# A change to a kernel

A Trainium2 kernel in raw Bass. Each change is traced through the code before it is run; then its result is given, and at the end why.

## The inputs

From the reference program:

~~~python
D_MODEL = 1024
BATCH = 1
SEQ = 256
DEPTH = 2
N_MIXERS = 2
N_A = (DEPTH + 1) // N_MIXERS
N_B = DEPTH // N_MIXERS
S5_WIDTH = D_MODEL
S5_GROUP = 16
S5_GROUPS = S5_WIDTH // S5_GROUP
S5_STATE = 64
S5_CHUNK = 128
S5_DT_MIN = 1e-3
S5_DT_MAX = 1e-1
N_HEADS = 8
HEAD_DIM = D_MODEL // N_HEADS
ATTN_WIDTH = N_HEADS * HEAD_DIM
MOBA_BLOCK = 256
MOBA_TOPK = 3
Q_BLOCK = 128
ROPE_THETA = 500000.0
ROT_DIM = HEAD_DIM // 4
D_FF = 2816
MACARON_WEIGHT = 0.5
EPS = 1e-6
GRID_W = 64
HEAD_DIM_2 = 64
ROPE_THETA_2 = 10000.0
NEG_INF = -1e30
A_HEADS = 8
A_KV_HEADS = 2
B_HEADS = 8
B_BRANCHES = ((128, 1), (512, 4), (2048, 16))
NUM_BUCKETS = 32
REL_MAX_DISTANCE = 1024
C_HEADS = 16
C_Q_RANK = 256
C_KV_RANK = 128
C_NOPE_DIM = 64
C_ROPE_DIM = 32
C_V_DIM = 64
D_FF_2 = 4 * D_MODEL
A_Q_W = A_HEADS * HEAD_DIM_2
A_KV_W = A_KV_HEADS * HEAD_DIM_2
B_W = B_HEADS * HEAD_DIM_2
AB_IN_W = A_Q_W + 2 * A_KV_W + 3 * B_W
AB_OUT_IN = A_Q_W + B_W
C_QK_DIM = C_NOPE_DIM + C_ROPE_DIM
def setup_inputs(seed=0):
    out = dict(first_inputs(seed))
    for name, value in second_inputs(seed + 1).items():
        if name != "x":
            out[name + "_2"] = value
    return out
def setup_inputs(seed=0):
    import zlib
    import numpy as np
    out = dict(_drawn_inputs(seed))
    spreads = {}
    factors = {'ffn_norm': 3.06,
     'mix_norm': 4.856,
     's5_a_re': 8.0,
     'moba_q_norm': 8.0,
     'moba_k_norm': 8.0,
     'norm_mix_g_2': 7.587,
     'norm_mlp_g_2': 2.716,
     'a_q_norm_g_2': 8.0,
     'a_k_norm_g_2': 8.0,
     'rel_bias_2': 3.854,
     'c_q_norm_g_2': 8.0,
     'c_kv_norm_g_2': 8.0,
     'final_norm_g_2': 2.713}
    for name, (base, spread) in spreads.items():
        noise = np.random.default_rng([zlib.crc32(name.encode()), seed]).standard_normal(out[name].shape)
        drawn = base * np.exp(spread * noise) if base else spread * noise
        out[name] = __import__('jax').numpy.asarray(drawn.astype(out[name].dtype))
    for name, factor in factors.items():
        out[name] = (out[name] * factor).astype(out[name].dtype)
    return out
~~~

## The kernel

This version passes the check below. Parts that the changes do not touch are left out, as marked.

~~~python
from contextlib import ExitStack
import numpy as np
import concourse.bass as bass
from concourse import mybir
ALU = mybir.AluOpType
ACT = mybir.ActivationFunctionType
AX = mybir.AxisListType
F32 = mybir.dt.float32
F32R = mybir.dt.float32r
BF16 = mybir.dt.bfloat16
P = 128
T = 256
TT = T // P
D = 1024
KT = D // P
CH = 2048
EPS = 1e-6
NSLOT = 3
NROW = 3
FFN_IT = 2816 // (2 * P)
MLP_IT = 4096 // (2 * P)
BODY = 6
NP_S5 = 32
NC = T // 2
NEG = -1e30
AB_ORDER = (0, 3, 1, 4, 2, 5, 6, 7, 8)
PI = 3.1415925
STAGES = [("ffn0", 3 * FFN_IT), ("s5", 12), ("ffn1", 3 * FFN_IT), ("ffn2", 3 * FFN_IT), ("moba", 16),
          ("ffn3", 3 * FFN_IT), ("ab", 13), ("mlp0", 2 * MLP_IT), ("mla", 9), ("mlp1", 2 * MLP_IT)]
FIRST = {}
N_CHUNKS = 0
# ... lines 32 to 34 left out
NORM_OF = {name: k for k, (name, _) in enumerate(STAGES)}
BEFORE = {}
# ... lines 37 to 42 left out
N_NORMS = len(STAGES) + 1
C_GAIN = 0
C_SD = C_GAIN + N_NORMS * KT
C_A = C_SD + KT
C_ID = C_A + 3 * NP_S5
C_RM = C_ID + P
C_RC = C_RM + 2 * TT * 16
C_RA = C_RC + 2 * TT * 16
C_END = C_RA + 2 * TT * 32
G_MQ, G_MK, G_AQ, G_AK, G_CQ, G_CKV, G_END = 0, 128, 256, 320, 384, 640, 768
def build(nc, wstream, xT, params, tgain, s5b, s5c, causal, onehot, logn, relb, out, scratch):
    ctx = ExitStack()
    sems = {}
    def S(name):
        if name not in sems:
            sems[name] = ctx.enter_context(nc.semaphore(name))
        return sems[name]
    at = [16512]
    def sb(name, shape, dt=F32, where=None):
        size = (2 if dt == BF16 else 4) * int(np.prod(shape[1:]))
        off = at[0] if where is None else where
        if where is None:
            at[0] += (size + 31) // 32 * 32
        return nc.alloc_sbuf_tensor_at(name, shape, dt, offset=off)
    with ctx:
        raw = sb("raw", [P, NSLOT, CH])
        whi = sb("whi", [P, NSLOT, CH], F32R)
        wlo = sb("wlo", [P, NSLOT, CH], F32R)
        h = sb("h", [P, KT, T])
        at[0] += 448
        xhi = sb("xhi", [P, KT, T], F32R)
        xlo = sb("xlo", [P, KT, T], F32R)
        gs = sb("gs", [P, 2, T])
        us = sb("us", [P, 2, T])
        at[0] += 32
        hid_at = at[0]
        hhi = sb("hhi", [P, 2, 2, T], F32R)
        hlo = sb("hlo", [P, 2, 2, T], F32R)
        sq_at = at[0]
        sq = sb("sq", [P, KT, T])
        hhi2 = sb("hhi2", [P, 2, T], F32R, where=sq_at + 4096)
        hlo2 = sb("hlo2", [P, 2, T], F32R, where=sq_at + 6144)
        par = sb("par", [P, C_END])
        ones = sb("ones", [P, P])
        power = sb("power", [P, 3])
        rstd = sb("rstd", [P, T])
        rtok = sb("rtok", [P, TT])
        base_r = at[0]
        Ec = sb("Ec", [P, NP_S5, NC])
        Es = sb("Es", [P, NP_S5, NC])
        BT = sb("BT", [P, 32, P])
        CL = sb("CL", [P, 2, 2, NP_S5, 32])
        K0 = sb("K0", [P, KT, P])
        lb_at = at[0]
        LB = sb("LB", [P, 2, 2, NP_S5, 32])
        assert at[0] <= nc.sbuf_usable_end, at[0]
        bt_at = base_r + 2 * 4 * NP_S5 * NC
        etmp = sb("etmp", [P, NP_S5, 64], where=bt_at)
# ... lines 101 to 103 left out
        UNIT = 2 * 2 * NC * 4
        places = [lb_at + n * UNIT for n in range(8)] + [hid_at + n * UNIT for n in range(4)]
        t1, t2, gst, p1, p2 = [[sb(f"{name}_{b}", [P, 2, 2, NC], where=places.pop(0)) for b in range(n)]
                               for name, n in (("t1", 2), ("t2", 2), ("gst", 2), ("p1", 3), ("p2", 2))]
        assert at[0] <= nc.sbuf_usable_end, at[0]
        at[0] = base_r
        at[0] += 64
        yhi = sb("yhi", [P, KT, T], F32R)
        ylo = sb("ylo", [P, KT, T], F32R)
        qT_at = at[0]
        qT = sb("qT", [P, 16, T])
        kT_at = at[0]
        kT = sb("kT", [P, 16, T])
        vtok = sb("vtok", [P, TT, D])
# ... lines 118 to 121 left out
        trr = [sb(f"trr{b}", [P, TT, 4]) for b in range(NROW)]
        krp = sb("krp", [P, TT, 96])
        mx = [sb(f"mx{b}", [P, TT]) for b in range(2)]
        nmx = [sb(f"nmx{b}", [P, TT]) for b in range(2)]
        rs = [sb(f"rs{b}", [P, TT]) for b in range(2)]
        rinv = [sb(f"rinv{b}", [P, TT]) for b in range(2)]
        lg_at = at[0]
        lg = [sb(f"lg{b}", [P, TT, T]) for b in range(2)]
        pm = [sb(f"pm{b}", [P, TT, T]) for b in range(2)]
        pT = [sb(f"pT{b}", [P, TT, T]) for b in range(2)]
        assert at[0] <= nc.sbuf_usable_end, at[0]
        qtok = sb("qtok", [P, TT, 8, 96], where=lg_at)
        cqhi = sb("cqhi", [P, 2, T], F32R, where=lg_at + 6144)
# ... lines 135 to 144 left out
        ps = ctx.enter_context(nc.psum_tensor("ps", [P, 8, 512], F32))
        block = ctx.enter_context(nc.Block())
        ident = par[:, C_ID:C_ID + P]
        def gain(k, j):
            return par[:, C_GAIN + k * KT + j:C_GAIN + k * KT + j + 1]
        def rope(c, n):
            v = par[:, c:c + 2 * TT * n].rearrange("p (a t n) -> p a t n", a=2, t=TT)
            return v[:, 0], v[:, 1]
        def at_iter(base, per, i):
            return base if i is None else i * per + base
        whi_b = [whi[:, s, :].rearrange("p (k m) -> p k m", k=KT) for s in range(NSLOT)]
        wlo_b = [wlo[:, s, :].rearrange("p (k m) -> p k m", k=KT) for s in range(NSLOT)]
        whi_d = [whi[:, s, :].rearrange("p (f m) -> p f m", f=2) for s in range(NSLOT)]
        wlo_d = [wlo[:, s, :].rearrange("p (f m) -> p f m", f=2) for s in range(NSLOT)]
        def hid_hi(b):
            return hhi2[:, :, :] if b == 2 else hhi[:, b, :, :]
        def hid_lo(b):
            return hlo2[:, :, :] if b == 2 else hlo[:, b, :, :]
        def bank2(b):
            return ps[:, b, :].rearrange("p (m t) -> p m t", m=2)
        def both(v):
            return v.unsqueeze(1).to_broadcast([P, 2, T])
        def half_bank(b, m):
            return ps[:, b, m * T:(m + 1) * T]
        names = ("dt", "x", "th", "k", "r", "s", "sh", "c", "mag", "lr", "li", "nr", "den", "cr", "ci",
                 "tA", "tB", "mag2", "e2c", "e2s")
        Q = {n: sm[:, i, :] for i, n in enumerate(names)}
# ... lines 172 to 174 left out
        def turn(e, g):
            return e[:, 2 * g:2 * g + 2, :].unsqueeze(2).to_broadcast([P, 2, 2, NC])
        def row(dst, W=256, norm=None, rope=None, v=None, dup=False, rev=False):
            return dict(dst=dst, W=W, norm=norm, rope=rope, v=v, dup=dup, rev=rev)
        def reversed_tiles(v):
            return v.rearrange("p m (t c) -> p (m t) c", t=TT)[:, :, ::-1]
        RM, RA, RC = (C_RM, 16), (C_RA, 32), (C_RC, 16)
        AB_ROWS = ([row(("q", 2 * q), norm=(4, 64, G_AQ), rope=(0, 4, 64, *RA)) for q in range(2)]
        + [row(("k", 0), W=128, norm=(2, 64, G_AK), rope=(0, 2, 64, *RA), v=(128, 128, 0), dup=True)]
        + [row(("q", 4 + 2 * q), rev=True) for q in range(2)] + [row(("k", 2 + 2 * q)) for q in range(2)]
        + [row(None, v=(0, 256, 128 + 256 * q)) for q in range(2)])
        TOK = {
# ... lines 187 to 199 left out
        HEADS = {
# ... lines 201 to 211 left out
        for hs in HEADS.values():
            for n, hd in enumerate(hs):
                hd["n_bias"] = sum(x["bias"] is not None for x in hs[:n])
        def n_keys(hd, t):
            return (t + 1) * P if hd["bias"] == "mask" else T
# ... lines 217 to 230 left out
        def tk_ready(st, c):
            if c["rope"]:
                return S(st + "_roped"), c["n_rope"] + 1
            if c["norm"]:
                return S(st + "_normed"), normed_upto(st, c)
            return S(st + "_tk"), 2 * c["n_dst"] + 2
        def evacuated(st, c):
            if c["v"]:
                return S(st + "_evac"), sum(x["v"] is not None for x in TOK[st][:c["q"] + 1])
            return S(st + "_tk"), 2 * c["n_dst"] + 2
        def normed_upto(st, c):
            return sum(TT * x["norm"][0] for x in TOK[st][:c["q"] + 1] if x["norm"])
        def token_major(k):
            return k < len(STAGES) and STAGES[k][0] in TOK
        def roots_upto(k):
            return sum(not token_major(n) for n in range(k + 1))
        @block.sync
        def _(sp):
            def load(n, i, slot):
                if i is not None or n >= NSLOT:
                    sp.wait_ge(S("wlo_ready"), at_iter(n - NSLOT + 1, NSLOT, i))
                src = wstream[n] if i is None else wstream[bass.ds(i * NSLOT + n, 1)].rearrange("o p c -> (o p) c")
                sp.dma_start(raw[:, slot, :], src).then_inc(S(f"raw_landed{slot}"), 16)
            load(0, None, 0)
# ... lines 255 to 269 left out
        def _(pool):
            n_chain = [0]
            def chain(ins):
                n_chain[0] += 1
                ins.then_inc(S("pool_chain"), 1)
                pool.wait_ge(S("pool_chain"), n_chain[0])
            def norm_scale(k):
                for b in range(4):
                    pool.wait_ge(S("squared"), 4 * k + b + 1)
                    if b:
                        chain(pool.tensor_tensor(sq[:, 0:2, :], sq[:, 0:2, :], sq[:, 2 * b:2 * b + 2, :], ALU.add))
                    else:
                        chain(pool.tensor_tensor(sq[:, 0, :], sq[:, 0, :], power[:, 2:3].to_broadcast([P, T]), ALU.add))
                pool.tensor_tensor(sq[:, 0, :], sq[:, 0, :], sq[:, 1, :], ALU.add).then_inc(S("ss_summed"), 1)
                if token_major(k):
                    pool.wait_ge(S("ms_copied"), [n for n in range(k + 1) if token_major(n)].index(k) + 1)
                    pool.tensor_tensor(rtok[:, :], rtok[:, :], power[:, 0:1].to_broadcast([P, TT]), ALU.pow)\
                        .then_inc(S("rtok_ready"), 1)
            def token_rows(st):
                rows = [c for c in TOK[st] if c["dst"]]
                def roots(c):
                    b = c["n_dst"] % NROW
                    hn, w, _g = c["norm"]
                    pool.wait_ge(S(st + "_sq"), c["n_norm"] + 1)
                    ms = tred[b][:, :, 0:hn]
                    chain(pool.tensor_scalar(ms, ms, 1.0 / w, EPS, ALU.mult, ALU.add))
                    pool.tensor_tensor(trr[b][:, :, 0:hn], ms,
                                       power[:, 0:1].unsqueeze(2).to_broadcast([P, TT, hn]), ALU.pow)\
                        .then_inc(S(st + "_root"), 1)
# ... lines 299 to 315 left out
                for n, c in enumerate(rows):
                    follows_norm = n > 0 and rows[n - 1]["norm"]
                    if c["norm"] and not follows_norm:
                        roots(c)
                    if n + 1 < len(rows) and c["norm"] and rows[n + 1]["norm"]:
# ... lines 321 to 323 left out
            def normalise(st):
                for s in range(len(HEADS[st])):
                    b = s % 2
                    pool.wait_ge(S(st + "_exp"), 2 * s + 2)
                    chain(pool.tensor_tensor(rinv[b][:, :], rs[b][:, :], power[:, 1:2].to_broadcast([P, TT]), ALU.pow))
                    pool.tensor_tensor(pm[b][:, :, :], pm[b][:, :, :],
                                       rinv[b][:, :].unsqueeze(2).to_broadcast([P, TT, T]), ALU.mult)\
                        .then_inc(S(st + "_pn"), 1)
            pool.memset(ones[:, :], 1.0 / D).then_inc(S("ones_set"), 1)
            pool.memset(power[:, 2:3], EPS * D / P)
            pool.memset(power[:, 1:2], -1.0)
            chain(pool.memset(power[:, 0:1], -0.5))
            norm_scale(0)
            pool.dma_start(braw[:, :, :, :], s5b.rearrange("p (r q n) -> p r q n", r=2, q=NP_S5)).then_inc(S("b_loaded"), 16)
            chain(pool.memset(LB[:, :, :, :, :], 0.0))
            chain(pool.memset(CL[:, :, :, :, :], 0.0))
# ... lines 340 to 378 left out
            def times_lambda(dst_re, dst_im, re, im, op_re, op_im):
                for dst, x, y, op in ((dst_re, re, im, op_re), (dst_im, im, re, op_im)):
                    chain(pool.tensor_tensor(dst, x, lr, ALU.mult))
                    chain(pool.tensor_tensor(tmp, y, li, ALU.mult))
                    chain(pool.tensor_tensor(dst, dst, tmp, op))
# ... lines 384 to 390 left out
            def add_turned(g):
                a, o = t1[g % 2], t2[g % 2]
                pool.wait_ge(S("s5_t"), g + 1)
                pool.tensor_tensor(a[:, :, 0, :], a[:, :, 0, :], o[:, :, 1, :], ALU.add).then_inc(S("s5_a"), 1)
                pool.tensor_tensor(a[:, :, 1, :], a[:, :, 1, :], o[:, :, 0, :], ALU.subtract).then_inc(S("s5_a"), 1)
# ... lines 396 to 437 left out
        def _(pe):
            def mm(o, l, r, first, last):
                return pe.matmul(o, l, r, start=first, stop=last, skip_group_check=True)
            def mm3(o, lhi, llo, rhi, rlo, first, last):
                mm(o, lhi, rhi, first, False)
                mm(o, lhi, rlo, False, False)
                return mm(o, llo, rhi, False, last)
            def chunk_ready(n, i):
                pe.wait_ge(S("wlo_ready"), at_iter(n + 1, BODY, i))
            def proj(n, i, bank, operand=None, wait_k=None, first_k=0, stop_k=None):
                ohi, olo = operand or (xhi, xlo)
                slot = n % NSLOT
                chunk_ready(n, i)
                for m in range(2 if stop_k is None else 1):
                    for k in range(first_k if m == 0 else 0, stop_k or KT):
                        if m == 0 and wait_k:
                            pe.wait_ge(*wait_k(k))
                        w = slice(m * P, (m + 1) * P)
                        last = mm3(half_bank(bank, m), whi_b[slot][:, k, w], wlo_b[slot][:, k, w],
                                   ohi[:, k, :], olo[:, k, :], k == 0, k == KT - 1)
                if stop_k is None:
                    last.then_inc(S("w_used"), 1)
            def proj_first(n, bank, wait_k, operand=None):
                ohi, olo = operand or (xhi, xlo)
                slot = n % NSLOT
                chunk_ready(n, None)
                for k in range(KT):
                    pe.wait_ge(*wait_k(k))
                    for m in range(2):
                        w = slice(m * P, (m + 1) * P)
                        last = mm3(half_bank(bank, m), whi_b[slot][:, k, w], wlo_b[slot][:, k, w],
                                   ohi[:, k, :], olo[:, k, :], k == 0 and m == 0, k == KT - 1)
                last.then_inc(S("w_used"), 1)
            def proj_tok(n, bank, W, wait_k=None):
                slot = n % NSLOT
                chunk_ready(n, None)
                order = [(tt, k) for k in range(KT) for tt in range(TT)] if wait_k else \
                    [(tt, k) for tt in range(TT) for k in range(KT)]
                for tt, k in order:
                    if tt == 0 and wait_k:
                        pe.wait_ge(*wait_k(k))
                    t = slice(tt * P, (tt + 1) * P)
                    last = mm3(ps[:, bank, tt * 256:tt * 256 + W], xhi[:, k, t], xlo[:, k, t],
                               whi_b[slot][:, k, 0:W], wlo_b[slot][:, k, 0:W],
                               k == 0 and (tt == 0 or not wait_k), k == KT - 1)
                last.then_inc(S("w_used"), 1)
            def x_wait(k_norm):
                return lambda k: (S("xlo_ready"), KT * k_norm + k + 1)
            def stats(k, tok=False):
                pe.wait_ge(S("ss_summed"), k + 1)
                if k == 0:
                    pe.wait_ge(S("ones_set"), 1)
                if tok:
                    for tt in range(TT):
                        last = mm(ps[:, 7, tt:tt + 1], sq[:, 0, tt * P:(tt + 1) * P], ones[:, 0:1], True, True)
                else:
                    last = mm(ps[:, 7, 0:T], ones[:, :], sq[:, 0, :], True, True)
                last.then_inc(S("ss_done"), 1)
            def down(st, n, i0, i, b, first=False, final=False):
                chunk_ready(n, i)
                slot = n % NSLOT
                per = 2 if st.startswith("ffn") else 3
                pe.wait_ge(S("hidden_lo_ready"), at_iter(BEFORE[st]["hlo"] + i0 + 1, per, i))
                for dt in range(KT):
                    for f in range(2):
                        w = slice(dt * P, (dt + 1) * P)
                        last = mm3(half_bank(dt // 2, dt % 2), whi_d[slot][:, f, w], wlo_d[slot][:, f, w],
                                   hid_hi(b)[:, f, :], hid_lo(b)[:, f, :], first and f == 0 and dt % 2 == 0,
                                   final and f == 1)
                    if final and dt % 2 == 1 and dt < KT - 1:
                        last.then_inc(S("acc_done"), 1)
                last.then_inc(S("w_used"), 1)
            def start_stage(k):
                if k == 0:
                    pe.wait_ge(S("ones_set"), 1)
                else:
                    pe.wait_ge(S("h_ready"), 4 * k)
            def ffn(st):
                F, k = FIRST[st], NORM_OF[st]
                proj_first(F, 4, x_wait(k))
                start_stage(k)
                proj(F + 1, None, 5)
                stats(k)
                def body(i):
                    for u in range(2):
                        b, n = (1 + u) % 2, F + 2 + 3 * u
                        proj(n, i, 4 + 2 * b)
                        if u == 0 and i is None:
                            pe.wait_ge(S("root_ready"), roots_upto(k))
                        proj(n + 1, i, 5 + 2 * b)
                        down(st, n + 2, u, i, u, first=u == 0 and i is None)
                body(None)
                with pe.Fori(1, (FFN_IT - 1) // 2) as i:
                    body(i)
                down(st, F + 3 * FFN_IT - 1, FFN_IT - 1, None, (FFN_IT - 1) % 2, final=True)
            def mlp(st):
                F, k = FIRST[st], NORM_OF[st]
                proj_first(F, 4, x_wait(k))
                stats(k)
                start_stage(k)
                def body(i):
                    for u in range(3):
                        n = F + 1 + 2 * u
                        proj(n, i, 4 + (1 + u) % 3)
                        down(st, n + 1, u, i, u, first=u == 0 and i is None)
                body(None)
                with pe.Fori(1, (MLP_IT - 1) // 3) as i:
                    body(i)
                down(st, F + 2 * MLP_IT - 1, MLP_IT - 1, None, (MLP_IT - 1) % 3, final=True)
            def s5():
                F, k = FIRST["s5"], NORM_OF["s5"]
                def turn_B(f):
                    if f >= 4:
                        pe.wait_ge(S("s5_bt"), f - 3)
                    r, i = f // 4, f // 2 % 2
                    for jj in range(4):
                        j = 4 * (f % 2) + jj
                        last = pe.transpose(ps[:, f % 4, jj * P:(jj + 1) * P],
                                            LB[:, r, i, 4 * j:4 * j + 4, :].rearrange("p a b -> p (a b)"), ident)
                    last.then_inc(S("s5_bT"), 1)
                proj_first(F, 4, x_wait(k))
                start_stage(k)
                pe.wait_ge(S("s5_prepared"), 1)
                pe.wait_ge(S("par_loaded"), 16)
                for f in range(4):
                    turn_B(f)
                stats(k)
                proj(F + 1, None, 5)
                for f in range(4, 8):
                    turn_B(f)
                proj(F + 2, None, 6)
                pe.wait_ge(S("s5_bt"), 5)
                for pr in range(NP_S5):
                    j, r = pr // 4, pr % 4
                    for ri in range(2):
                        last = pe.matmul(ps[32 * r:32 * r + 32, 0, 32 * j:32 * j + 32], LB[:, ri, 1, pr, :],
                                         CL[:, ri, 0, pr, :], start=ri == 0, stop=ri == 1, skip_group_check=True)
                last.then_inc(S("s5_bT"), 1)
                pe.wait_ge(S("root_ready"), roots_upto(k))
                proj(F + 3, None, 7)
                pe.wait_ge(S("s5_k0"), 4)
                pe.wait_ge(S("s5_bt"), 8)
                def drive(g):
                    if g < 3:
                        pe.wait_ge(S("s5_u"), (1, 2, 4)[g])
                    else:
                        pe.wait_ge(S("s5_t"), g - 2)
                    j = g // 2
                    for rr in range(2):
                        rows = slice(32 * (2 * (g % 2) + rr), 32 * (2 * (g % 2) + rr) + 32)
                        for ri in range(2):
                            for i in range(2):
                                last = pe.matmul(ps[:, 2 + 2 * (g % 3) + rr, ri * NC:(ri + 1) * NC],
                                                 BT[rows, 16 * ri + 8 * i + j, :], sq[rows, j, i:T:2],
                                                 start=i == 0, stop=i == 1, skip_group_check=True)
                    last.then_inc(S("s5_v"), 1)
                def read_out(g):
                    j = g // 2
                    if g % 2 == 0:
                        if j >= 2:
                            pe.wait_ge(S("s5_yd"), j - 1)
                        mm(ps[:, j % 2, 0:T:2], K0[:, j, :], sq[:, j, 0:T:2], True, False)
                    pe.wait_ge(S("s5_h"), 2 * g + 2)
                    for rr in range(2):
                        r = 2 * (g % 2) + rr
                        rows = slice(32 * r, 32 * r + 32)
                        for ri in range(2):
                            mm(ps[rows, j % 2, 2:T:2], CL[:, ri, 1, 4 * j + r, :],
                               p1[g % 3][:, rr, ri, 0:NC - 1], False, ri == 1)
                        for ri in range(2):
                            last = mm(ps[rows, j % 2, 1:T:2], CL[:, ri, 0, 4 * j + r, :],
                                      p1[g % 3][:, rr, ri, :], False, ri == 1)
                    last.then_inc(S("s5_y"), 1)
                for g in range(3):
# ... lines 612 to 617 left out
                for q in range(1, 4):
                    proj(F + 4 + q, None, 4 + q)
                proj_first(F + 8, 0, lambda k: (S("s5_ylo"), k // 2 + 1), operand=(yhi, ylo))
                for q in range(1, 4):
                    proj(F + 8 + q, None, q, operand=(yhi, ylo))
            def transposes(st, c):
                n = c["n_dst"]
                b, bank = n % NROW, 2 + n % 2
                pe.wait_ge(*tk_ready(st, c))
                if n >= 2:
                    pe.wait_ge(S(st + "_rowT"), n - 1)
                src = tsq[b] if c["dup"] else tk[b]
                for m in range(2):
                    for t in range(TT):
                        if c["dst"][0] == "ckv" and m == 1:
                            o, x = ps[0:96, bank, T + t * P:T + (t + 1) * P], krp[:, t, :]
                        else:
                            o, x = ps[:, bank, m * T + t * P:m * T + (t + 1) * P], src[:, t, m * P:(m + 1) * P]
                        last = pe.transpose(o, x, ident)
                last.then_inc(S(st + "_rowt"), 1)
            def project_rows(st):
                F, k = FIRST[st], NORM_OF[st]
                rows = TOK[st]
                waiting = []
                for c in rows:
                    q = c["q"]
                    if q >= 3:
                        pe.wait_ge(*evacuated(st, rows[q - 3]))
                    proj_tok(F + q, 4 + q % 3, c["W"] + (c["v"][1] if c["v"] and c["dst"] else 0),
                             wait_k=x_wait(k) if q == 0 else None)
                    if q == 0:
                        start_stage(k)
                        stats(k, tok=True)
                        if st == "ab":
                            dilated_rows()
                    if len(waiting) == NROW or (waiting and not c["dst"]):
                        transposes(st, waiting.pop(0))
                    if c["dst"]:
                        waiting.append(c)
                for c in waiting[:1] if st == "mla" else waiting:
                    transposes(st, c)
            def attention(st, o_banks):
                F, hs = FIRST[st], HEADS[st]
                n = len(hs)
                FO = F + len(TOK[st]) + (3 if st == "mla" else 0)
                def head_ready(k):
                    return S(st + "_olo"), k + 1
                def turn(s):
                    pe.wait_ge(S(st + "_pn"), s + 1)
                    if s >= 2:
                        pe.wait_ge(S(st + "_ptc"), s - 1)
                    for kt in range(TT):
                        for t in range(TT):
                            if n_keys(hs[s], t) <= kt * P:
                                continue
                            last = pe.transpose(ps[:, 2 + s % 2, kt * T + t * P:kt * T + (t + 1) * P],
                                                pm[s % 2][:, t, kt * P:(kt + 1) * P], ident)
                    last.then_inc(S(st + "_pt"), 1)
                def pv(s):
                    hd = hs[s]
                    pe.wait_ge(S(st + "_ptc"), s + 1)
                    if hd["tile"] >= 2:
                        pe.wait_ge(S(st + "_olo"), hd["tile"] - 1)
                    for kt in range(TT):
                        q0 = kt * P if hd["bias"] == "mask" else 0
                        o = ps[hd["row"]:hd["row"] + hd["dv"], 4 + hd["tile"] % 2, q0:T]
                        last = pe.matmul(o, vtok[:, kt, hd["v"]:hd["v"] + hd["dv"]], pT[s % 2][:, kt, q0:T],
                                         start=kt == 0, stop=kt == TT - 1, skip_group_check=True)
                    last.then_inc(S(st + "_pv"), 1)
                def scores(s):
                    hd = hs[s]
                    if s >= 2:
                        pe.wait_ge(S(st + "_exp"), 2 * (s - 1))
                    for t in range(TT):
                        w = n_keys(hd, t)
                        last = pe.matmul(ps[:, s % 2, t * T:t * T + w], hd["q"][:, t * P:(t + 1) * P], hd["k"][:, 0:w],
                                         start=True, stop=True, skip_group_check=True)
                    last.then_inc(S(st + "_sc"), 1)
                if st == "mla":
# ... lines 697 to 700 left out
                else:
                    pe.wait_ge(S(st + "_rowT"), sum(c["dst"] is not None for c in TOK[st]))
                    pe.wait_ge(S(st + "_evac"), sum(c["v"] is not None for c in TOK[st]))
                    if st == "ab":
                        pe.wait_ge(S("bvec_ready"), 1)
                for s in range(n + 3):
# ... lines 707 to 712 left out
                    if s >= n and s < n + 2:
                        k0, k1 = ((0, 4), (4, 6))[s - n]
                        proj(FO, None, o_banks[0], operand=(yhi, ylo), wait_k=head_ready, first_k=k0, stop_k=k1)
                for q in range(4):
                    proj(FO + q, None, o_banks[q], operand=(yhi, ylo), wait_k=head_ready if q == 0 else None,
                         first_k=6 if q == 0 else 0)
            def dilated_rows():
                pe.wait_ge(S("rb_loaded"), 48)
                pe.matmul(ps[0:8, 1, :], rb[:, :], oh[:, :], start=True, stop=True).then_inc(S("bvec_sum"), 1)
            def mla_up():
                F = FIRST["mla"] + 2
# ... lines 724 to 759 left out
                def keys():
                    chunk_ready(F + 2, None)
                    slot = (F + 2) % NSLOT
                    for m in range(8):
                        w = slice(m * P, (m + 1) * P)
                        last = mm3(half_bank(4 + m // 2, m % 2), whi[:, slot, w], wlo[:, slot, w],
                                   ckhi[:, :], cklo[:, :], True, True)
                        if m % 2 == 1:
                            last.then_inc(S("mla_kn"), 1)
                def values(tt):
                    slot = (F + 2) % NSLOT
                    pe.wait_ge(S("mla_qtok"), 2 * (2 + tt) + 2)
                    t = slice(tt * P, (tt + 1) * P)
                    for half in range(2):
                        c = slice(1024 + 512 * half, 1536 + 512 * half)
                        last = mm3(ps[:, 2 * tt + half, :], ckhi[:, t], cklo[:, t], whi[:, slot, c],
                                   wlo[:, slot, c], True, True)
                        last.then_inc(S("mla_v") if (tt, half) != (1, 1) else S("w_used"), 1)
                up(0)
# ... lines 779 to 805 left out
            for n, j in enumerate((0, 1, 6, 7)):
                if j == 6:
                    pe.wait_ge(S("final_sq"), 4)
                last = mm(ps[:, 7, 0:T], ones[:, :], sq[:, j, :], n == 0, n == 3)
            last.then_inc(S("ss_done"), 1)
        @block.scalar
        def _(act):
            def split_hi(n, i=None):
                slot = n % NSLOT
                act.wait_ge(S(f"raw_landed{slot}"), at_iter(16 * (n // NSLOT + 1), 16 * BODY // NSLOT, i))
                if i is not None or n >= NSLOT:
                    act.wait_ge(S("w_used"), at_iter(n - NSLOT + 1, BODY, i))
                act.copy(whi[:, slot, :], raw[:, slot, :]).then_inc(S("whi_ready"), 1)
# ... lines 819 to 831 left out
            def out_projection(st, F):
                for q in range(3):
                    split_hi(F + q + 2)
                x_high(NORM_OF[st] + 1, before_last=lambda: split_hi(F + 5))
            def root(k):
                act.wait_ge(S("ss_done"), k + 1)
                if token_major(k):
                    act.copy(rtok[:, :], ps[:, 7, 0:TT]).then_inc(S("ms_copied"), 1)
                else:
                    act.activation(rstd[:, :], ps[:, 7, 0:T], ACT.Sqrt).then_inc(S("root_ready"), 1)
            def silu(st, i0, i):
                act.wait_ge(S("gate_scaled"), at_iter(BEFORE[st]["gs"] + i0 + 1, 2, i))
                act.activation(gs[:, :, :], gs[:, :, :], ACT.Silu).then_inc(S("gate_activated"), 1)
            def hidden(st, i0, i, b, per, n_old):
                act.wait_ge(S("hidden_ready"), at_iter(BEFORE[st]["hid"] + i0 + 1, per, i))
                if n_old is not None:
                    act.wait_ge(S("w_used"), at_iter(n_old + 1, BODY, i))
                act.copy(hid_hi(b), us[:, :, :]).then_inc(S("hidden_hi_ready"), 1)
            def ffn(st):
                F = FIRST[st]
                split_hi(F + 2)
                root(NORM_OF[st])
                split_hi(F + 3)
                silu(st, 0, None)
                hidden(st, 0, None, 0, 2, None)
                with act.Fori(0, (FFN_IT - 1) // 2) as i:
                    for u in range(2):
                        c = F + 2 + 3 * u
                        split_hi(c + 2, i)
                        split_hi(c + 3, i)
                        silu(st, 1 + u, i)
                        hidden(st, 1 + u, i, (1 + u) % 2, 2, F + 3 * (1 + u) - 2)
                        split_hi(c + 4, i)
                split_hi(F + 3 * FFN_IT + 1)
                x_high(NORM_OF[st] + 1)
            def mlp(st):
                F = FIRST[st]
# ... lines 869 to 880 left out
            def s5_angles():
                act.wait_ge(S("par_loaded"), 16)
                act.activation(Q["dt"], log_dt, ACT.Exp).then_inc(S("s5_dt"), 1)
                act.wait_ge(S("s5_x"), 1)
                act.activation(Q["mag"], Q["x"], ACT.Exp).then_inc(S("s5_mag"), 1)
                act.wait_ge(S("s5_red"), 1)
                act.activation(Q["s"], Q["r"], ACT.Sin).then_inc(S("s5_sin"), 1)
                act.activation(Q["sh"], Q["r"], ACT.Sin, scale=0.5).then_inc(S("s5_sin"), 1)
            def s5():
                F, k = FIRST["s5"], NORM_OF["s5"]
                def copy_B(f):
                    act.wait_ge(S("s5_bT"), f + 1)
                    act.copy(BT[:, 4 * f:4 * f + 4, :], ps[:, f % 4, :].rearrange("p (a b) -> p a b", a=4))\
                        .then_inc(S("s5_bt"), 1)
# ... lines 895 to 922 left out
            def project_rows(st):
                F, k = FIRST[st], NORM_OF[st]
                waiting = []
                def evacuate(c):
                    q, bank = c["q"], 4 + c["q"] % 3
                    act.wait_ge(S("w_used"), F + q + 1)
                    if q == 0:
# ... lines 930 to 952 left out
                def turned(c):
# ... lines 954 to 957 left out
                    if kind in "qk":
# ... lines 959 to 962 left out
                        else:
                            act.copy(dst, bank2(bank)).then_inc(S(st + "_rowT"), 1)
                    elif kind == "cq":
                        act.copy(cqhi[:, :, :], bank2(bank)).then_inc(S("mla_cqhi"), 1)
                    else:
                        act.copy(ckhi[:, :], half_bank(bank, 0)).then_inc(S("mla_ckhi"), 1)
                        act.copy(kT[64:96, 0, :], half_bank(bank, 1)[64:96]).then_inc(S("mla_kr"), 1)
                for q, c in enumerate(TOK[st]):
                    split_hi(F + q + 2)
                    if q == 0:
                        root(k)
                    if st == "mla" and q == 1:
                        turned(waiting.pop(0))
                    evacuate(c)
                    if len(waiting) == NROW or (waiting and not c["dst"]):
                        turned(waiting.pop(0))
                    if c["dst"]:
                        waiting.append(c)
                if st == "mla":
                    split_hi(F + 4)
                for c in waiting:
                    turned(c)
            def attention(st):
# ... lines 986 to 1023 left out
            def mla_up():
                F = FIRST["mla"] + 2
                def queries(u):
                    for tt in range(TT):
                        if tt == 1 and u % 2 == 1:
                            act.wait_ge(S("w_used"), F + u // 2 + 1)
                        else:
                            act.wait_ge(S("mla_up"), 3 * (u // 2) + 2 * (u % 2) + tt + 1)
                        if u >= 2 and tt == 0:
                            act.wait_ge(S("mla_qt"), 2 * (u - 1))
                        act.copy(qtok[:, tt, 4 * (u % 2):4 * (u % 2) + 4, :],
                                 ps[:, 2 * (u % 2) + tt, 0:384].rearrange("p (h d) -> p h d", h=4))\
                            .then_inc(S("mla_qtok"), 1)
                def turned_unit(u):
                    for m in range(2):
                        act.wait_ge(S("mla_qt"), 2 * u + m + 1)
                        act.copy(qT[0:96, 4 * u + 2 * m:4 * u + 2 * m + 2, :], bank2(4 + 2 * (u % 2) + m)[0:96])\
                            .then_inc(S("mla_qTc"), 1)
# ... lines 1042 to 1081 left out
        def _(dve):
            n_chain = [0]
            def chain(ins):
                n_chain[0] += 1
                ins.then_inc(S("dve_chain"), 1)
                dve.wait_ge(S("dve_chain"), n_chain[0])
            def split_lo(n, i=None):
                slot = n % NSLOT
                dve.wait_ge(S("whi_ready"), at_iter(n + 1, BODY, i))
                dve.tensor_tensor(wlo[:, slot, :], raw[:, slot, :], whi[:, slot, :], ALU.subtract)\
                    .then_inc(S("wlo_ready"), 1)
            def x_low(k, j):
                dve.wait_ge(S("xhi_ready"), KT * k + j + 1)
                dve.scalar_tensor_tensor(out=xlo[:, j, :], in0=h[:, j, :], scalar=gain(k, j), in1=xhi[:, j, :],
                                         op0=ALU.mult, op1=ALU.subtract).then_inc(S("xlo_ready"), 1)
# ... lines 1097 to 1110 left out
            def inverse_root(k):
                n = roots_upto(k)
                dve.wait_ge(S("root_ready"), n)
                dve.reciprocal(rstd[:, :], rstd[:, :]).then_inc(S("rstd_ready"), 1)
                dve.wait_ge(S("rstd_ready"), n)
            def gate(st, i0, i, b, n_gate):
                dve.wait_ge(S("w_used"), at_iter(n_gate + 1, BODY, i))
                if i0 > 0:
                    dve.wait_ge(S("hidden_ready"), at_iter(BEFORE[st]["hid"] + i0, 2, i))
                dve.tensor_tensor(gs[:, :, :], bank2(4 + 2 * b), both(rstd[:, :]), ALU.mult)\
                    .then_inc(S("gate_scaled"), 1)
# ... lines 1122 to 1137 left out
            def acc_landed(st, n):
                return lambda b: (S("acc_done"), BEFORE[st]["acc"] + b + 1) if b < 3 else (S("w_used"), n)
            def ffn(st):
                F, k = FIRST[st], NORM_OF[st]
                split_lo(F + 2)
                inverse_root(k)
                gate(st, 0, None, 0, F)
                split_lo(F + 3)
                hidden(st, 0, None, 0, 2, F + 1)
                with dve.Fori(0, (FFN_IT - 1) // 2) as i:
                    for u in range(2):
                        c = F + 2 + 3 * u
                        split_lo(c + 2, i)
                        gate(st, 1 + u, i, (1 + u) % 2, c)
                        split_lo(c + 3, i)
                        hidden(st, 1 + u, i, (1 + u) % 2, 2, c + 1)
                        split_lo(c + 4, i)
                n = F + 3 * FFN_IT
                advance(k + 1, 0.5, range(4), acc_landed(st, n), lambda b: split_lo(n + 1) if b == 1 else None)
# ... lines 1157 to 1169 left out
            def out_projection(st, F, banks):
                advance(NORM_OF[st] + 1, 1.0, banks, lambda b: (S("w_used"), F + b + 1),
                        before=lambda b: split_lo(F + b + 2))
            def s5_coefficients():
                TT_, TS = dve.tensor_tensor, dve.tensor_scalar
# ... lines 1175 to 1217 left out
                def turn_back(g):
                    b = g % 2
                    dve.wait_ge(S("s5_v"), g + 1)
                    if g >= 2:
                        dve.wait_ge(S("s5_scan"), 4 * (g - 1))
                        dve.wait_ge(S("s5_a"), 2 * (g - 1))
                    v = ps[:, 2 + 2 * (g % 3):4 + 2 * (g % 3), 0:2 * NC].rearrange("p r (i c) -> p r i c", i=2)
                    dve.tensor_tensor(t1[b][:, :, :, :], v, turn(Ec, g), ALU.mult)
                    dve.tensor_tensor(t2[b][:, :, :, :], v, turn(Es, g), ALU.mult).then_inc(S("s5_t"), 1)
                def skip(j):
                    dve.wait_ge(S("s5_y"), 2 * j + 2)
                    dve.scalar_tensor_tensor(out=sq[:, j, :], in0=sq[:, j, :], scalar=par[:, C_SD + j:C_SD + j + 1],
                                             in1=half_bank(j % 2, 0), op0=ALU.mult, op1=ALU.add)\
                        .then_inc(S("s5_yd"), 1)
                def gelu_low(j):
                    dve.wait_ge(S("s5_ghi"), j + 1)
                    dve.tensor_tensor(xlo[:, j, :], sq[:, j, :], xhi[:, j, :], ALU.subtract).then_inc(S("s5_glo"), 1)
# ... lines 1235 to 1272 left out
            def project_rows(st):
                F, k = FIRST[st], NORM_OF[st]
                for q, c in enumerate(TOK[st]):
                    split_lo(F + q + 2)
                    if st == "ab" and q == 0:
                        dve.wait_ge(S("bvec_sum"), 1)
                        dve.wait_ge(S("rb_loaded"), 48)
                        dve.tensor_tensor(bvec[:, :], ps[0:8, 1, :], lgn[:, :], ALU.add).then_inc(S("bvec_ready"), 1)
                    if not c["norm"]:
                        continue
                    if st == "mla" and q == 1:
                        dve.wait_ge(S("mla_cqhi"), 1)
                        dve.tensor_tensor(cqlo[:, :, :], bank2(2), cqhi[:, :, :], ALU.subtract)\
                            .then_inc(S("mla_cqlo"), 1)
                    hn, w, g = c["norm"]
                    b = c["n_dst"] % NROW
                    if c["n_norm"] == 0 and st == "moba":
                        dve.wait_ge(S("tg_loaded"), 16)
                    dve.wait_ge(S(st + "_root"), c["n_norm"] + 1)
                    dve.wait_ge(S(st + "_tk"), 2 * c["n_dst"] + 2)
                    for t in range(TT):
                        for hd in range(hn):
                            x = tk[b][:, t, hd * w:(hd + 1) * w]
                            dve.scalar_tensor_tensor(out=x, in0=x, scalar=trr[b][:, t, hd:hd + 1], in1=tg[:, g:g + w],
                                                     op0=ALU.mult, op1=ALU.mult).then_inc(S(st + "_normed"), 1)
# ... lines 1298 to 1339 left out
            def mla_up():
                F = FIRST["mla"] + 2
# ... lines 1342 to 1395 left out
def by_feature(w, cols):
    k, n = w.shape
    return w.reshape(k // P, P, n // cols, cols).transpose(2, 1, 0, 3).reshape(n // cols, P, -1)
def by_rows(w):
    f, d = w.shape
    return w.reshape(f // (2 * P), 2, P, d).transpose(0, 2, 1, 3).reshape(f // (2 * P), P, 2 * d)
def widened(c):
    out = np.zeros(c.shape[:2] + (CH,), np.float32)
    out[:, :, :c.shape[2]] = c
    return out
def interleaved(ups, down):
    out = []
    for i in range(len(down) + 1):
        if i < len(down):
            out += [u[i] for u in ups]
        if i > 0:
            out.append(down[i - 1])
    return np.stack(out)
def rope_table(pos, theta, dim):
    inv = theta ** (-np.arange(0, dim, 2, dtype=np.float32) / np.float32(dim))
    return pos.astype(np.float32)[:, None] * inv.astype(np.float32)[None, :]
def token_table(ang):
    both_ = np.stack([np.cos(ang), np.sin(ang)]).astype(np.float32)
    return both_.reshape(2, TT, P, -1).transpose(2, 0, 1, 3).reshape(P, -1)
def buckets():
    d = np.arange(-(T - 1), T)
    n = np.abs(d)
    nf = np.maximum(n, 1).astype(np.float32)
    large = 8 + (np.log(nf / 8) / np.float32(np.log(1024 / 8)) * 8).astype(np.int32)
    b = np.where(d > 0, 16, 0) + np.where(n < 8, n, np.minimum(large, 15))
    count = (n <= 64).astype(int) + ((n % 4 == 0) & (n <= 256)) + ((n % 16 == 0) & (n <= 1024))
    return b, count
def kernel(**inputs):
# ... lines 1429 to 1431 left out
    def swiglu(l, s):
        return interleaved([by_feature(a["ffn_w_gate"][l, s], 256), by_feature(a["ffn_w_up"][l, s], 256)],
                           by_rows(a["ffn_w_down"][l, s]))
    def mlp(l):
        return interleaved([by_feature(a["mlp_w1_2"][l], 256)], by_rows(a["mlp_w2_2"][l]))
# ... lines 1437 to 1454 left out
    def states(x):
        return x.reshape(NP_S5, 2, 64).transpose(1, 2, 0).reshape(P, NP_S5)
# ... lines 1457 to 1479 left out
    args = [nc.dram_tensor("in_" + n, v.shape, F32, kind="ExternalInput").ap() for n, v in arrays.items()]
    out = nc.dram_tensor("out_hT", (D, T), F32, kind="ExternalOutput").ap()
    scratch = nc.dram_tensor("bias_rows", (8, 512), F32, kind="Internal").ap()
# ... lines 1483 to 1486 left out
~~~

## The check

Each version is built for the chip and then run in the instruction-level simulator with its race detector on. The run must end, and the outputs must be finite and agree with the reference within bounds. A version can fail by a data race, a semaphore race, a deadlock, NaN or inf, wrong values, a read of memory that it has not written, or a refusal by the build. The simulator fills memory that was never written with NaN and refuses most reads of bytes that still belong to an earlier tile.

## Change 1, to the kernel above

~~~diff
--- before.py
+++ after.py
@@ -64,17 +64,19 @@
         if where is None:
             at[0] += (size + 31) // 32 * 32
         return nc.alloc_sbuf_tensor_at(name, shape, dt, offset=off)
+    def moving_at():
+        at[0] += (stationary_at[0] + 448 - at[0]) % 512
     with ctx:
         raw = sb("raw", [P, NSLOT, CH])
+        stationary_at = [at[0]]
         whi = sb("whi", [P, NSLOT, CH], F32R)
         wlo = sb("wlo", [P, NSLOT, CH], F32R)
         h = sb("h", [P, KT, T])
-        at[0] += 448
+        moving_at()
         xhi = sb("xhi", [P, KT, T], F32R)
         xlo = sb("xlo", [P, KT, T], F32R)
         gs = sb("gs", [P, 2, T])
         us = sb("us", [P, 2, T])
-        at[0] += 32
         hid_at = at[0]
         hhi = sb("hhi", [P, 2, 2, T], F32R)
         hlo = sb("hlo", [P, 2, 2, T], F32R)
@@ -85,6 +87,7 @@
         par = sb("par", [P, C_END])
         ones = sb("ones", [P, P])
         power = sb("power", [P, 3])
+        zrow = sb("zrow", [1, 64], BF16)
         rstd = sb("rstd", [P, T])
         rtok = sb("rtok", [P, TT])
         base_r = at[0]
@@ -107,7 +110,7 @@
                                for name, n in (("t1", 2), ("t2", 2), ("gst", 2), ("p1", 3), ("p2", 2))]
         assert at[0] <= nc.sbuf_usable_end, at[0]
         at[0] = base_r
-        at[0] += 64
+        moving_at()
         yhi = sb("yhi", [P, KT, T], F32R)
         ylo = sb("ylo", [P, KT, T], F32R)
         qT_at = at[0]
@@ -125,6 +128,7 @@
         nmx = [sb(f"nmx{b}", [P, TT]) for b in range(2)]
         rs = [sb(f"rs{b}", [P, TT]) for b in range(2)]
         rinv = [sb(f"rinv{b}", [P, TT]) for b in range(2)]
+        moving_at()
         lg_at = at[0]
         lg = [sb(f"lg{b}", [P, TT, T]) for b in range(2)]
         pm = [sb(f"pm{b}", [P, TT, T]) for b in range(2)]
@@ -330,6 +334,7 @@
                                        rinv[b][:, :].unsqueeze(2).to_broadcast([P, TT, T]), ALU.mult)\
                         .then_inc(S(st + "_pn"), 1)
             pool.memset(ones[:, :], 1.0 / D).then_inc(S("ones_set"), 1)
+            pool.memset(zrow[:, :], 0.0).then_inc(S("ones_set"), 1)
             pool.memset(power[:, 2:3], EPS * D / P)
             pool.memset(power[:, 1:2], -1.0)
             chain(pool.memset(power[:, 0:1], -0.5))
@@ -486,13 +491,15 @@
             def stats(k, tok=False):
                 pe.wait_ge(S("ss_summed"), k + 1)
                 if k == 0:
-                    pe.wait_ge(S("ones_set"), 1)
+                    pe.wait_ge(S("ones_set"), 2)
                 if tok:
                     for tt in range(TT):
                         last = mm(ps[:, 7, tt:tt + 1], sq[:, 0, tt * P:(tt + 1) * P], ones[:, 0:1], True, True)
                 else:
                     last = mm(ps[:, 7, 0:T], ones[:, :], sq[:, 0, :], True, True)
                 last.then_inc(S("ss_done"), 1)
+            def settle():
+                mm(ps[0:32, 7, T:T + 64], zrow[0:1, 0:32], zrow[0:1, 0:64], True, True)
             def down(st, n, i0, i, b, first=False, final=False):
                 chunk_ready(n, i)
                 slot = n % NSLOT
@@ -509,7 +516,7 @@
                 last.then_inc(S("w_used"), 1)
             def start_stage(k):
                 if k == 0:
-                    pe.wait_ge(S("ones_set"), 1)
+                    pe.wait_ge(S("ones_set"), 2)
                 else:
                     pe.wait_ge(S("h_ready"), 4 * k)
             def ffn(st):
@@ -518,9 +525,12 @@
                 start_stage(k)
                 proj(F + 1, None, 5)
                 stats(k)
+                settle()
                 def body(i):
                     for u in range(2):
                         b, n = (1 + u) % 2, F + 2 + 3 * u
+                        if u == 0 and i is not None:
+                            settle()
                         proj(n, i, 4 + 2 * b)
                         if u == 0 and i is None:
                             pe.wait_ge(S("root_ready"), roots_upto(k))
@@ -535,9 +545,12 @@
                 proj_first(F, 4, x_wait(k))
                 stats(k)
                 start_stage(k)
+                settle()
                 def body(i):
                     for u in range(3):
                         n = F + 1 + 2 * u
+                        if u == 0 and i is not None:
+                            settle()
                         proj(n, i, 4 + (1 + u) % 3)
                         down(st, n + 1, u, i, u, first=u == 0 and i is None)
                 body(None)
@@ -562,9 +575,11 @@
                 for f in range(4):
                     turn_B(f)
                 stats(k)
+                settle()
                 proj(F + 1, None, 5)
                 for f in range(4, 8):
                     turn_B(f)
+                settle()
                 proj(F + 2, None, 6)
                 pe.wait_ge(S("s5_bt"), 5)
                 for pr in range(NP_S5):
@@ -574,6 +589,7 @@
                                          CL[:, ri, 0, pr, :], start=ri == 0, stop=ri == 1, skip_group_check=True)
                 last.then_inc(S("s5_bT"), 1)
                 pe.wait_ge(S("root_ready"), roots_upto(k))
+                settle()
                 proj(F + 3, None, 7)
                 pe.wait_ge(S("s5_k0"), 4)
                 pe.wait_ge(S("s5_bt"), 8)
@@ -650,8 +666,10 @@
                         stats(k, tok=True)
                         if st == "ab":
                             dilated_rows()
+                        settle()
                     if len(waiting) == NROW or (waiting and not c["dst"]):
                         transposes(st, waiting.pop(0))
+                        settle()
                     if c["dst"]:
                         waiting.append(c)
                 for c in waiting[:1] if st == "mla" else waiting:
~~~

### Trace

1. Hunks in order.
- `moving_at()` and `stationary_at` replace the fixed pads `448` and `64`; the pad `32` is dropped. They move `gs`/`us`/`hid_at`, `base_r` and everything after them. A third `moving_at()` comes before `lg_at`.
- `zrow` is a new [1,64] BF16 tile, placed before `rstd`.
- Pool gains a memset of `zrow`, which increments `ones_set`.
- Both waits on `ones_set` rise from 1 to 2.
- `settle()` is a new matmul writing `ps[0:32, 7, T:T+64]`: bank 7, columns 256 to 319, quadrant 0, start and stop both set, no wait and no increment.
- `settle()` is called in `ffn` after `stats` and at loop body starts, likewise in `mlp`, three times in `s5`, and in `project_rows` after `stats` and after each transposed row.

2. Layout, first part.
- `raw` takes 16512 to 41088, so `stationary_at[0]` = 41088.
- `whi` ends at 65664, `wlo` at 90240, `h` at 98432.
- (41088 + 448 − 98432) mod 512 = 448, which equals the old pad.
- `xhi` starts at 98880; `us` ends at 119360 = `hid_at`.
- `hhi`/`hlo` end at 127552, `sq` at 135744.
- `C_END` = 88 + 8 + 96 + 128 + 64 + 64 + 128 = 576, so `par` ends at 138048.
- `ones` ends at 138560, `power` at 138592, `zrow` at 138720, `rstd` at 139744, `rtok` at 139776 = `base_r`.

3. S5 space.
- `Ec`, `Es`, `BT`, `CL` and `LB` are 16384 bytes each and `K0` is 4096: 86016 in all. The end of `LB` is 225792.
- By the Trainium skill's SBUF page the active partition ends at 229376, which leaves 3584 bytes after `LB`, `sm` included; growth is 96 bytes. Offset 16512 at the start already sits above a 16 KiB scratch.
- The aliases (`places`, `bt_at`) are relative to `lb_at`, `hid_at` and `base_r`. Four units of 2048 fill `hhi`/`hlo` exactly, as before. No overlap appears.

4. Attention space. (41536 − 139776) mod 512 = 64, again the old pad. `yhi` starts at 139840 and `vtok` ends at 197184. Lines 118 to 121 are left out, so the total cannot be formed. Growth is 96 plus at most 511 bytes. `qtok` and `cqhi` hang on `lg_at` and move with it. The printed lines show no refusal.

5. Is `zrow` written before its first read? Pool does the `ones` memset (increment), then the `zrow` memset (increment). The first `settle` follows `start_stage(0)` and `stats(0)`, both waiting for `ones_set` at 2. Two increments exist in the printed lines, so 2 means both memsets completed. Later settles follow on the same PE queue. This closes uninitialised data and any ambiguity in the wait.

6. Operand legality. Both operands are BF16 on partition 0, K = 1, M = 32, N = 64. The output starts at partition 0 and lies inside one bank: columns 256 to 319 are bytes 1024 to 1279 of 2048. FP32 is the PSUM destination. Pool writes only SBUF. Legal.

7. Do the written bits damage a sum? `start=True` clears bits of bank 7, quadrant 0. The next use of bank 7 by `proj` starts each half with `k == 0`. `down` accumulates in banks 0 to 3. `proj_first(F, 4, ...)` is in bank 4, and in `mlp` the hidden projections use banks 5, 6 and 4. No open group in bank 7 is cut. In `s5`, the third settle precedes `proj(F + 3, None, 7)`, which overwrites. Values stay right.

8. Loop settles in `ffn`: is the up projection in bank 7 still being read?
- Body trip i, u = 0 gives b = 1: gate bank 6, up bank 7, hidden index 2i+1.
- `down` at u = 1 waits for `hidden_lo_ready` at base + 2 + 2i, which is hidden index 2i+1. That value needs `us`, formed after bank 7 was read (part of `hidden` is left out, but it feeds `hidden_ready` before the low split).
- Body None: down u = 1 waits base + 2. Trip 1 begins with settle after it. A middle trip, i = 3: the preceding down waited base + 6, hidden index 5, made at trip 2, u = 0. The last trip, i = 5, waits likewise on trip 4, base + 10.
- The read precedes the settle on every trip.

9. Settles right after `stats` in `ffn`.
- PE: `mm(ps[:, 7, 0:T], ones, sq)` with `ss_done`; then `settle()` writes bank 7, partitions 0 to 31, columns 256 to 319. Nothing stands between.
- ACT: `act.wait_ge(S("ss_done"), k + 1)`, then `act.activation(rstd[:, :], ps[:, 7, 0:T], ACT.Sqrt)`.
- Bytes are disjoint: columns 0 to 255 against 256 to 319. The bank and quadrant are the same.
- What holds the settle until the Sqrt ends? `pe.wait_ge(S("root_ready"), roots_upto(k))` comes later, inside `body(None)` after `proj(n, i, 6)`. The settle is before it. `start_stage` waited earlier, on `h_ready`, which concerns the previous advance.
- So no line orders the settle with the read. The Trainium skill's PSUM page says a TensorE write and a ScalarE read in one bank × quadrant collide at disjoint columns too, and asks for a guard by bank.

10. The same question elsewhere.
- `mlp`: `stats`, `start_stage`, `settle`. `h_ready` at 4k was already met before the sum of squares of norm k, so it orders nothing against `root`.
- `project_rows`: `stats(k, tok=True)` writes columns 0 and 1; ACT copies `ps[:, 7, 0:TT]` after `ss_done`. The settle follows without a wait for `ms_copied`.
- `s5`: the first two settles stand before `root_ready`; the third stands after it and is closed.

11. How likely is overlap in time? The settle streams 64 columns directly behind the statistics matmul, while ACT starts only after the semaphore arrives. The settle may usually be finished first. That is timing and no ordering. A detector working on order by bank reports it; one comparing bytes alone sees disjoint ranges.

12. Deadlock: `settle` adds no wait, and the only raised waits have two sources. None.

13. Ranking. Layout, `zrow`, written bits and the loop settles close. The one open place is the settle behind `stats`, first met in `ffn0`: an unordered PE write beside ACT's Sqrt read of bank 7, quadrant 0. The forecast is a PSUM bank conflict reported as a race. Doubt remains because the columns are disjoint and the settle is short; if only bytes are compared, the change passes.

Verdict before the run: it fails with a data race (chance of passing: 45 in 100).

### Result

The version failed with a data race.

~~~text
PsumBankConflict: PSUM bank conflict (core 0): Activation READ(ps) and the earlier PE WRITE(ps) both use PSUM bank 7, partitions 0-31, and nothing orders them: the earlier instruction is PE instruction #98 and engine Activation is only synchronized with PE instructions through #97.
Prior Instruction I-1137 :  PE Matmult out=[dt.float32@ps_set+3840:[[4096, 32], [1, 64]]] in=[dt.bfloat16@zrow_65_set:[[64, 1], [1, 64]], dt.bfloat16@zrow_65_set:[[64, 1], [1, 32]]] start_tensor_calc=True stop_tensor_calc=True tile_size=(32, 32) tile_position=(0, 0) 
Current Instruction I-9232 : ACT Activation wait:S[ss_done]>=1 out=[dt.float32@rstd_66_set:[[256, 128], [1, 256]]] in=[dt.float32@ps_set+3584:[[4096, 128], [1, 256]], 0, 1, 0] func=ActivationFunctionType.Sqrt  update:S[root_ready]++1
~~~

## Trying a fix

Steps 9 and 10 found it: PE #98 is the settle behind `stats(k)` (#97), and ACT's Sqrt I-9232, released by `ss_done`, reads bank 7, partitions 0-31, unordered with it. The same slip stands in `mlp`, `project_rows` and the first two settles of `s5`.

~~~diff
--- before.py
+++ after.py
@@ -499,6 +499,8 @@
                     last = mm(ps[:, 7, 0:T], ones[:, :], sq[:, 0, :], True, True)
                 last.then_inc(S("ss_done"), 1)
-            def settle():
-                mm(ps[0:32, 7, T:T + 64], zrow[0:1, 0:32], zrow[0:1, 0:64], True, True)
+            def settle(n=None, bank=7):
+                if n is not None:
+                    chunk_ready(n, None)
+                mm(ps[0:32, bank, T:T + 64], zrow[0:1, 0:32], zrow[0:1, 0:64], True, True)
             def down(st, n, i0, i, b, first=False, final=False):
                 chunk_ready(n, i)
@@ -526,5 +528,5 @@
                 proj(F + 1, None, 5)
                 stats(k)
-                settle()
+                settle(F + 2, 6)
                 def body(i):
                     for u in range(2):
@@ -546,5 +548,5 @@
                 stats(k)
                 start_stage(k)
-                settle()
+                settle(F + 1, 5)
                 def body(i):
                     for u in range(3):
@@ -576,9 +578,9 @@
                     turn_B(f)
                 stats(k)
-                settle()
+                settle(F + 1, 5)
                 proj(F + 1, None, 5)
                 for f in range(4, 8):
                     turn_B(f)
-                settle()
+                settle(F + 2, 6)
                 proj(F + 2, None, 6)
                 pe.wait_ge(S("s5_bt"), 5)
@@ -667,5 +669,5 @@
                         if st == "ab":
                             dilated_rows()
-                        settle()
+                        settle(F + 1, 5)
                     if len(waiting) == NROW or (waiting and not c["dst"]):
                         transposes(st, waiting.pop(0))
~~~

Each settle behind `stats` now writes the bank of the next projection, after that projection's own chunk wait, so it has the same ordering and no new deadlock; the projection's start then overwrites it. Settles left in bank 7 follow `root_ready`, a hidden-low wait or a row's readiness. The risk is an unordered bank 7 reader in the left-out lines, or a fault that the first stop hid. Chance of passing: 86 in 100.

The patched version passed the check.

The run confirms that the conflict is gone; it was not run on a chip. The patch cures the fault, and each moved `settle` only takes its projection's own wait earlier, so no part of the change is lost. "the first two settles of `s5`" is certain for the first alone: for the second, after `turn_B(f)`, it guesses at left-out ACT lines. That hunk, the `mlp` one and the `project_rows` one were not tested alone.

## Why change 1 failed

The deciding rule is in the message and in the Trainium skill's PSUM page: two engines are kept apart by bank and 32-partition quadrant, not by bytes. Before the change, the next bank 7 write in `ffn` was `proj(n + 1, i, 5 + 2 * b)`, behind the `root_ready` wait. The page measures disjoint columns colliding on a chip, with wrong data for the reader. Whether this short matmul would still overlap the Sqrt is not run.

The trace in hindsight. The forecast was right. Step 9 decided it: the right pair, bank and missing order.

Step 8 is false in "The last trip, i = 5": `FFN_IT` is 11 and `pe.Fori(1, 5)` ends at i = 4, so the preceding `down` waits for base + 8, made in trip 3, not base + 10. Its conclusion does not change.

Step 1 is false in two places. `gs` and `us` do not move, since step 2 finds the pad before `xhi` unchanged; the first to move is `hid_at`, by the dropped 32 bytes. And `settle()` does not follow "each transposed row": the rows left for the closing loop of `project_rows` get none. Step 9 names `h_ready` for `start_stage`, but in `ffn0`, where the message points, `start_stage(0)` waits for `ones_set`. None of these touches the verdict.

Step 13 says the "loop settles close", yet the `mlp` loop settles were never traced, and neither were the settles after `transposes(st, waiting.pop(0))`, which its "one open place" passes over. The patched version leaves them in bank 7, and it passed. Step 8 rests partly on the left-out `hidden`, as it says. In step 10, whether the second `s5` settle is also unordered depends on unprinted ACT lines; the first `ffn` conflict does not.

The result settles step 11's doubt about the check: disjoint columns are no excuse. It leaves timing on a chip open.

To carry over. When a matmul is added to a PSUM bank that another engine reads or writes, find the wait that orders the two, whichever comes first, by bank and quadrant rather than by columns; a wait that comes later on the PE queue does not protect it.
